# A change to a kernel

A Trainium2 kernel in raw Bass. Each change is traced through the code before it is run; then its result is given, and at the end why.

## The inputs

From the reference program:

~~~python
D_MODEL = 1024
BATCH = 1
SEQ = 1024
DEPTH = 1
DEC_BATCH = 1
DEC_SEQ = 64
PAST_LEN = 2048
CHUNK = 64
SB_HEADS = 16
SB_HEAD_DIM = 64
SB_WIDTH = SB_HEADS * SB_HEAD_DIM
SB_BLOCK = 128
GM_GROUPS = 8
GM_GROUP_DIM = 128
GM_WIDTH = GM_GROUPS * GM_GROUP_DIM
GM_CHUNK = 128
D_FF = 2816
CONV_WIDTH = 3
EPS = 1e-6
IN_WIDTH = 2 * GM_WIDTH + 3 * SB_WIDTH
kernel_name = "hybrid_stream_gmlp_stickbreak_convffn"
_drawn_inputs = setup_inputs
def setup_inputs(seed: int = 0) -> dict:
    key = jax.random.key(seed)
    ks = jax.random.split(key, 32)
    f32 = jnp.float32
    def nrm(k, shape, scale):
        return jax.random.normal(k, shape, f32) * scale
    def gain(k, shape):
        return 1.0 + 0.02 * jax.random.normal(k, shape, f32)
    L = DEPTH
    return {
        "x_prompt": nrm(ks[0], (BATCH, SEQ, D_MODEL), 1.0),
        "x_sample": nrm(ks[1], (DEC_BATCH, DEC_SEQ, D_MODEL), 1.0),
        "cache_sb_k": nrm(ks[2], (L, DEC_BATCH, PAST_LEN, SB_HEADS, SB_HEAD_DIM), 1.0),
        "cache_sb_v": nrm(ks[3], (L, DEC_BATCH, PAST_LEN, SB_HEADS, SB_HEAD_DIM), 1.0),
        "state_ffn_conv": nrm(ks[4], (L, DEC_BATCH, CONV_WIDTH - 1, 2 * D_FF), 1.0),
        "g_pre_mix": gain(ks[5], (L, D_MODEL)),
        "w_in": nrm(ks[6], (L, D_MODEL, IN_WIDTH), D_MODEL ** -0.5),
        "ln_v_g": gain(ks[7], (L, GM_WIDTH)),
        "ln_v_b": nrm(ks[8], (L, GM_WIDTH), 0.02),
        "w_s": nrm(ks[9], (L, GM_GROUPS, GM_CHUNK, GM_CHUNK), 0.5 * GM_CHUNK ** -0.5),
        "b_s": gain(ks[10], (L, GM_GROUPS, GM_CHUNK)),
        "w_gate": nrm(ks[11], (L, D_MODEL, 2 * D_MODEL), D_MODEL ** -0.5),
        "b_gate": nrm(ks[12], (L, 2 * D_MODEL), 0.01),
        "w_branch_a": nrm(ks[13], (L, GM_WIDTH, D_MODEL), GM_WIDTH ** -0.5),
        "w_branch_b": nrm(ks[14], (L, SB_WIDTH, D_MODEL), SB_WIDTH ** -0.5),
        "w_o": nrm(ks[15], (L, D_MODEL, D_MODEL), D_MODEL ** -0.5),
        "g_post_mix": gain(ks[16], (L, D_MODEL)),
        "g_pre_ffn": gain(ks[17], (L, D_MODEL)),
        "w_up": nrm(ks[18], (L, D_MODEL, 2 * D_FF), D_MODEL ** -0.5),
        "w_conv": nrm(ks[19], (L, CONV_WIDTH, 2 * D_FF), CONV_WIDTH ** -0.5),
        "b_conv": nrm(ks[20], (L, 2 * D_FF), 0.02),
        "w_down": nrm(ks[21], (L, D_FF, D_MODEL), D_FF ** -0.5),
        "g_post_ffn": gain(ks[22], (L, D_MODEL)),
    }
def setup_inputs(seed=0):
    import zlib
    import numpy as np
    out = dict(_drawn_inputs(seed))
    spreads = {}
    factors = {'ln_v_g': 22.955,
     'ln_v_b': 24.162,
     'b_s': 5.163,
     'b_gate': 8.0,
     'g_post_mix': 3.481,
     'g_pre_ffn': 2.776,
     'b_conv': 3.462,
     'g_post_ffn': 49.63,
     'cache_sb_k': 3.872}
    for name, (base, spread) in spreads.items():
        noise = np.random.default_rng([zlib.crc32(name.encode()), seed]).standard_normal(out[name].shape)
        drawn = base * np.exp(spread * noise) if base else spread * noise
        out[name] = __import__('jax').numpy.asarray(drawn.astype(out[name].dtype))
    for name, factor in factors.items():
        out[name] = (out[name] * factor).astype(out[name].dtype)
    return out
~~~

## The kernel

This version passes the check below. Parts that the changes do not touch are left out, as marked.

~~~python
import itertools
from contextlib import ExitStack
import concourse.bass as bass
from concourse import mybir
from concourse.alu_op_type import AluOpType as ALU
ACT = mybir.ActivationFunctionType
F32 = mybir.dt.float32
F32R = mybir.dt.float32r
I32 = mybir.dt.int32
P = 128
D = 1024
KT = D // P
SEQ, DEC, PAST = 1024, 64, 2048
# ... lines 14 to 16 left out
FF = 2816
FT = FF // P
GAP = 2
COLS = GAP + SEQ + GAP + DEC
NCH = 3
CH = COLS // NCH
SCOL = GAP + SEQ + GAP
TILES = SEQ // P + 1
SLOT = 1024
FFN_SLOTS = 6
EPS = 1e-6
SCALE = DH ** -0.5
RSQRT_MAGIC = float(0x5F3759DF)
def rows(m):
    return P if m < TILES - 1 else DEC
def col(m):
    return GAP + m * P if m < TILES - 1 else SCOL
class Place:
    def __init__(self, nc, start, size):
        self.nc, self.at, self.end = nc, start, start + size
# ... lines 37 to 55 left out
class Chain:
    def __init__(self, eng, sem, start=0):
        self.eng, self.sem, self.n = eng, sem, start
    def step(self, ins):
        self.n += 1
        ins.then_inc(self.sem, 1)
        self.eng.wait_ge(self.sem, self.n)
class Weights:
# ... lines 64 to 71 left out
        self.raw, self.hi, self.lo = buffers
# ... lines 73 to 90 left out
    def ready(self, pe, n):
        pe.wait_ge(self.split, n * 2 + (self.CREDIT + 2))
def hold(eng, passed):
    eng.sem_inc(passed)
def three_passes(nc, out, stat_hi, stat_lo, mov_hi, mov_lo, first, last):
    nc.tensor.matmul(out, stat_hi, mov_lo, start=first, stop=False)
    nc.tensor.matmul(out, stat_hi, mov_hi, start=False, stop=False)
    return nc.tensor.matmul(out, stat_lo, mov_hi, start=False, stop=last)
def rsqrt_steps(nc, chain, v, y, t, scale):
    vec = nc.vector
    chain.step(vec.tensor_scalar(v, v, scale, EPS, ALU.mult, ALU.add))
    chain.step(vec.tensor_scalar(t.bitcast(I32), v.bitcast(I32), 1, None, ALU.logical_shift_right))
    chain.step(vec.tensor_scalar(y.bitcast(I32), t.bitcast(I32), -1.0, RSQRT_MAGIC, ALU.mult, ALU.add))
    for _ in range(3):
        chain.step(vec.scalar_tensor_tensor(out=t, in0=y, scalar=-0.5, in1=y, op0=ALU.mult, op1=ALU.mult))
        chain.step(vec.tensor_tensor(t, t, v, ALU.mult))
        chain.step(vec.scalar_tensor_tensor(out=y, in0=t, scalar=1.5, in1=y, op0=ALU.add, op1=ALU.mult))
# ... lines 108 to 110 left out
        last = eng.memset(a[:, :, GAP + SEQ:SCOL].bitcast(F32), 0.0)
    return last
PAR = {"b_gate": 0, "b_s": 16, "b_conv": 24, "w_conv0": 128, "w_conv1": 172, "w_conv2": 256,
       "state0": 384, "state1": 428}
MASKED = -1.0e30
class Scratch:
    def __init__(self, nc):
        def dram(name, shape):
            return nc.dram_tensor(name, shape, F32, kind="Internal").ap()
# ... lines 120 to 127 left out
        self.x2 = dram("x2_scratch", (SEQ + DEC, D))
def build_layer(nc, a, o):
# ... lines 130 to 137 left out
    par = small("par", [P, 512])
# ... lines 139 to 154 left out
def feature_part(nc, out, ring, slot, pair, chunk, first=0, count=3 * KT):
    c = slice(chunk * CH, (chunk + 1) * CH)
    for at in range(first, first + count):
# ... lines 158 to 161 left out
        last = nc.tensor.matmul(out[:, 0:CH], stat[:, slot, w], mov[:, k, c], start=(at == 0), stop=(at == 3 * KT - 1))
    return last
def phase_project(nc, a, o, d, ident, par, hT, start, size):
# ... lines 165 to 168 left out
    SLOTS = 3
    WIDE = TILES * P
# ... lines 171 to 177 left out
        return sum(1 for kind in KINDS[:n] if kind in "VKB")
    def splits_before(n):
        return sum(1 for kind in KINDS[:n] if kind in "QKB")
# ... lines 181 to 186 left out
    with ExitStack() as ctx:
        s = Sems(nc, ctx, "p1")
        f = Place(nc, start, size)
        ring = Weights(nc, s, Weights.buffers("p1", SLOTS, f, f))
# ... lines 191 to 194 left out
        hi = [f("p1_hi0", [P, WIDE]), f("p1_hi1", [P, WIDE])]
        lo = [f("p1_lo0", [P, WIDE]), f("p1_lo1", [P, WIDE])]
        tok = [f("p1_tok0", [P, WIDE]), f("p1_tok1", [P, WIDE])]
        par_rows = f("par_rows", [P, 4, P])
        g_row = f("g_pre_row", [P, D])
        lng = f("ln_g_row", [P, D])
        lnb = f("ln_b_row", [P, D])
        junk = f("p1_squares", [P, D])
# ... lines 203 to 205 left out
        ss = f("ss", [P, TILES])
        rstd = f("rstd", [P, TILES])
        tmp = f("rs_tmp", [P, TILES])
# ... lines 209 to 217 left out
        def tiles(buf):
            return buf[:].rearrange("p (m c) -> p m c", c=P)
        with nc.Block() as block:
            @block.sync
            def _(sp):
# ... lines 223 to 283 left out
            def _(pool):
# ... lines 285 to 313 left out
            def _(pe):
# ... lines 315 to 379 left out
            def _(act):
                def square(m):
                    act.wait_ge(s(f"x_ready{m}"), 16)
                    nc.scalar.activation(junk[0:rows(m), :], x_tok[0:rows(m), m, :], ACT.Square,
                                         accum_out=ss[0:rows(m), m:m + 1]).then_inc(s("squares"), 1)
                    act.wait_ge(s("squares"), m + 1)
# ... lines 386 to 401 left out
                def round_off(n):
                    b, kind = n % 2, KINDS[n]
                    if kind == "B":
                        act.wait_ge(s("taken"), 3 * turns_before(n) + 3)
                        src, size = tok[turns_before(n) % 2], WIDE
                    else:
                        act.wait_ge(s("line"), ENDS[n])
                        src, size = line[b], COLS
                    if hi_units(n):
                        act.wait_ge(s(f"hi_stored{b}"), 16 * hi_units(n))
                    if KINDS[n - 2] in "QKB":
                        act.wait_ge(s("lo"), splits_before(n - 2) + 1)
                    nc.scalar.activation(hi[b][:, 0:size].bitcast(F32R), src[:, 0:size], ACT.Copy).then_inc(s("hi"), 1)
                def take(n):
                    t, j = turns_before(n), n % KT
                    for b in range(3):
                        act.wait_ge(s("turned"), 3 * t + b + 1)
                        m0, m1, r = 4 * b, min(4 * b + 4, TILES), rows(4 * b)
                        src = psA[0:r, b, 0:(m1 - m0) * P].rearrange("p (m c) -> p m c", c=P)
                        if KINDS[n] == "V":
                            nc.scalar.activation(v_tok[0:r, m0:m1, j * P:(j + 1) * P], src, ACT.Gelu_apprx_tanh).then_inc(s("taken"), 1)
                            continue
                        if b == 0 and tok_units(t):
                            act.wait_ge(s(f"tok_stored{t % 2}"), 16 * tok_units(t))
                        if b == 0 and KINDS[n - 2] == "B":
                            act.wait_ge(s("lo"), splits_before(n - 2) + 1)
                        nc.scalar.activation(tiles(tok[t % 2])[0:r, m0:m1, :], src, ACT.Copy).then_inc(s("taken"), 1)
# ... lines 429 to 465 left out
            def _(dve):
                ch = Chain(dve, s("dve_chain"))
# ... lines 468 to 511 left out
                for g in range(GROUPS):
# ... lines 513 to 517 left out
                    for t in range(3):
# ... lines 519 to 524 left out
                        bias = bs[:, g, 0:size].unsqueeze(1).to_broadcast([P, count, size])
# ... lines 526 to 529 left out
def phase_prompt_attention(nc, a, d, ident, par, hT, start, size):
# ... lines 531 to 564 left out
    with ExitStack() as ctx:
        s = Sems(nc, ctx, "p4")
        f = Place(nc, start, size)
        ring = Weights(nc, s, Weights.buffers("p4", 2, f, f))
# ... lines 569 to 583 left out
        psD = ctx.enter_context(nc.psum_tensor("p4_psD", [P, 3, 512], F32))
        psY = ctx.enter_context(nc.psum_tensor("p4_psY", [P, 512], F32))
        with nc.Block() as block:
            @block.sync
            def _(sp):
# ... lines 589 to 648 left out
            def _(pool):
# ... lines 650 to 680 left out
            def _(pe):
# ... lines 682 to 759 left out
            def _(act):
# ... lines 761 to 779 left out
                def gate(e):
                    n, c = e // NCH, e % NCH
                    bias = PAR["b_gate"] + (n % 2) * KT + n // 2
# ... lines 783 to 785 left out
                    nc.scalar.activation(gates[:, e % GST, :], psD[:, e % 3, 0:CH], ACT.Sigmoid,
                                         bias=par[:, bias:bias + 1]).then_inc(s("gate"), 1)
# ... lines 788 to 804 left out
            def _(dve):
# ... lines 806 to 833 left out
def phase_sample_attention(nc, a, d, ident, yaT, start, size):
# ... lines 835 to 859 left out
    with ExitStack() as ctx:
        s = Sems(nc, ctx, "p5")
        f = Place(nc, start, size)
        ring = Weights(nc, s, Weights.buffers("p5", 2, f, f))
# ... lines 864 to 883 left out
        psD = ctx.enter_context(nc.psum_tensor("p5_psD", [P, 2, 512], F32))
        psY = ctx.enter_context(nc.psum_tensor("p5_psY", [P, 512], F32))
        halves = (slice(0, DH), slice(DH, P))
        with nc.Block() as block:
            @block.sync
            def _(sp):
# ... lines 890 to 968 left out
            def _(pool):
# ... lines 970 to 1001 left out
            def _(pe):
# ... lines 1003 to 1073 left out
            def _(act):
# ... lines 1075 to 1116 left out
            def _(dve):
# ... lines 1118 to 1183 left out
def phase_merge(nc, a, d, ybT, mgT, rf, rf_size):
    w_b = a["w_branch_b"][0].rearrange("(k p) c -> p k c", p=P)
    SLOTS = 3
    BANKS = 6
# ... lines 1188 to 1192 left out
    with ExitStack() as ctx:
        s = Sems(nc, ctx, "p6")
        f = Place(nc, rf, rf_size)
        ring = Weights(nc, s, Weights.buffers("p6", SLOTS, f, f))
# ... lines 1197 to 1200 left out
        with nc.Block() as block:
            @block.sync
            def _(sp):
# ... lines 1204 to 1224 left out
            def _(pool):
# ... lines 1226 to 1231 left out
            def _(pe):
# ... lines 1233 to 1242 left out
            def _(act):
# ... lines 1244 to 1252 left out
                ready = [0, 0, 0]
# ... lines 1254 to 1265 left out
            def _(dve):
                clear_gaps(nc, nc.vector, *ybT).then_inc(s("gaps"), 1)
                for i, (c, h) in enumerate(LOADS):
                    dve.wait_ge(s("yb_hi"), i + 1)
                    for c0, c1 in SPANS[c]:
                        last = nc.vector.tensor_tensor(ybT[1][:, h * HK:(h + 1) * HK, c0:c1], stage[:, i % 3, :, c0 - c * CH:c1 - c * CH],
                                                       ybT[0][:, h * HK:(h + 1) * HK, c0:c1].bitcast(F32), ALU.subtract)
                    last.then_inc(s("yb_lo"), 1)
                def lo(q):
                    n, c = ORDER[q]
                    dve.wait_ge(s("merged_hi"), q + 1)
                    nc.vector.tensor_tensor(mgT[1][:, n, c * CH:(c + 1) * CH], ta[:, q % BANKS, :],
                                            mgT[0][:, n, c * CH:(c + 1) * CH].bitcast(F32), ALU.subtract).then_inc(s("merged_lo"), 1)
                for q in range(len(ORDER)):
# ... lines 1280 to 1282 left out
                    nc.vector.tensor_tensor(gb[:, b, :], ps[:, b, 0:CH], gb[:, b, :], ALU.mult).then_inc(s("gated"), 1)
                    dve.wait_ge(s("gated"), q + 1)
                    dve.wait_ge(s(f"ta_ready{b}"), 16 * use)
                    nc.vector.tensor_tensor(ta[:, b, :], ta[:, b, :], gb[:, b, :], ALU.add).then_inc(s("merged"), 1)
# ... lines 1287 to 1289 left out
def phase_output(nc, a, ident, mgT, x2_dram, ffn_ring, r0, r0_size, rf, rf_size):
# ... lines 1291 to 1295 left out
    with ExitStack() as ctx:
# ... lines 1297 to 1310 left out
        h2 = f("p7_h2", [P, 2, D])
        junk = f("p7_squares", [P, D])
        own_raw = g("p7_w_raw", [P, RAW - 2, SLOT])
        w_raw = [next_raw[:, 0, :], next_raw[:, 1, :], own_raw[:, 0, :], own_raw[:, 1, :]]
        ss = f("p7_ss", [P, 2, 2])
        rstd = f("p7_rstd", [P, 2, 2])
        tmp = f("p7_tmp", [P, 2, 2])
        ps = ctx.enter_context(nc.psum_tensor("p7_ps", [P, 2, D], F32))
        psT = ctx.enter_context(nc.psum_tensor("p7_psT", [P, 2, KT, P], F32))
        with nc.Block() as block:
            @block.sync
            def _(sp):
# ... lines 1323 to 1332 left out
                sp.dma_start(g_post[:], a["g_post_mix"].to_broadcast([P, D])).then_inc(s("g_ready"), 16)
                sp.dma_start(g_ffn[:], a["g_pre_ffn"].to_broadcast([P, D])).then_inc(s("g_ready"), 16)
                for m in range(TILES):
                    if m >= 2:
                        sp.wait_ge(s("x2_ready"), m - 1)
                    src = a["x_prompt"][0, m * P:(m + 1) * P, :] if m < TILES - 1 else a["x_sample"][0]
                    sp.dma_start(x[0:rows(m), m % 2, :], src).then_inc(s(f"x_ready{m % 2}"), 16)
            @block.gpsimd
            def _(pool):
                for n in range(AHEAD):
                    pool.wait_ge(s(f"next_ready{n}"), 16)
                    nc.gpsimd.tensor_scalar(next_hi[:, n, :], next_raw[:, n, :], 1.0, 0.0, ALU.mult, ALU.add).then_inc(s("next_split"), 1)
                    pool.wait_ge(s("next_split"), 2 * n + 1)
                    nc.gpsimd.tensor_tensor(next_lo[:, n, :], next_raw[:, n, :], next_hi[:, n, :].bitcast(F32),
                                            ALU.subtract).then_inc(s("next_split"), 1)
                for m in range(TILES):
                    pool.wait_ge(s("x2_ready"), m + 1)
                    pool.dma_start(x2_dram[m * P:m * P + rows(m), :], y[0:rows(m), m % 2, :]).then_inc(s(f"x2_stored{m % 2}"), 16)
# ... lines 1351 to 1353 left out
            def _(pe):
                def product(m):
                    for c in range(2):
                        if m >= 2 and c == 0:
                            pe.wait_ge(s("y_scaled"), m - 1)
                        for k in range(KT):
# ... lines 1360 to 1362 left out
                            last = three_passes(
                                nc, ps[0:rows(m), m % 2, c * 512:(c + 1) * 512], mgT[0][:, k, col(m):col(m) + rows(m)],
                                mgT[1][:, k, col(m):col(m) + rows(m)], w_hi[:, slot, at:at + 512],
                                w_lo[:, slot, at:at + 512], k == 0, k == KT - 1)
                    last.then_inc(s("product"), 1)
                def turn(m):
# ... lines 1369 to 1371 left out
                    for k in range(KT):
                        last = nc.tensor.transpose(psT[:, m % 2, k, 0:rows(m)], h2[0:rows(m), m % 2, k * P:(k + 1) * P],
                                                   ident[0:rows(m), 0:rows(m)])
                    last.then_inc(s("h2_turned"), 1)
                product(0)
                product(1)
                for m in range(TILES):
                    if m + 2 < TILES:
                        product(m + 2)
                    turn(m)
            @block.scalar
            def _(act):
                def hi(m):
                    act.wait_ge(s("h2_turned"), m + 1)
                    nc.scalar.activation(h2T[0][:, :, col(m):col(m) + rows(m)], psT[:, m % 2, :, 0:rows(m)],
                                         ACT.Copy).then_inc(s("h2T_hi"), 1)
                for n in range(8):
                    act.wait_ge(s(f"raw_ready{n % RAW}"), 16 * (n // RAW + 1))
                    nc.scalar.activation(w_hi[:, n, :], w_raw[n % RAW], ACT.Copy).then_inc(s("w_hi"), 1)
                act.wait_ge(s("ss_set"), 1)
                for m in range(TILES):
                    r = rows(m)
                    act.wait_ge(s("product"), m + 1)
                    if m >= 2:
                        act.wait_ge(s("h2_ready"), m - 1)
                    nc.scalar.activation(junk[0:r, :], ps[0:r, m % 2, :], ACT.Square,
                                         accum_out=ss[0:r, m % 2, 0:1]).then_inc(s("squares"), 1)
                    act.wait_ge(s("squares"), 2 * m + 1)
                    if m >= LAG:
                        hi(m - LAG)
                    act.wait_ge(s("x2_ready"), m + 1)
                    nc.scalar.activation(junk[0:r, :], y[0:r, m % 2, :], ACT.Square,
                                         accum_out=ss[0:r, m % 2, 1:2]).then_inc(s("squares"), 1)
                    act.wait_ge(s("squares"), 2 * m + 2)
                for m in range(TILES - LAG, TILES):
                    hi(m)
            @block.vector
            def _(dve):
                for n in range(8):
                    dve.wait_ge(s("w_hi"), n + 1)
                    nc.vector.tensor_tensor(w_lo[:, n, :], w_raw[n % RAW], w_hi[:, n, :].bitcast(F32),
                                            ALU.subtract).then_inc(s("w_lo"), 1)
                ch = Chain(dve, s("dve_chain"))
                nc.vector.memset(ss[:], 1.0).then_inc(s("ss_set"), 1)
                ch.step(clear_gaps(nc, nc.vector, *h2T))
                dve.wait_ge(s("g_ready"), 32)
                def lo(m):
                    c = slice(col(m), col(m) + rows(m))
                    dve.wait_ge(s("h2T_hi"), m + 1)
                    nc.vector.tensor_tensor(h2T[1][:, :, c], psT[:, m % 2, :, 0:rows(m)], h2T[0][:, :, c].bitcast(F32),
                                            ALU.subtract).then_inc(s("h2T_lo"), 1)
                for m in range(TILES):
                    r, b = rows(m), m % 2
                    dve.wait_ge(s("squares"), 2 * m + 1)
                    rsqrt_steps(nc, ch, ss[0:r, b, 0:1], rstd[0:r, b, 0:1], tmp[0:r, b, 0:1], 1.0 / D)
                    if m >= 2:
                        dve.wait_ge(s(f"x2_stored{b}"), 16 * (m // 2))
                    nc.vector.scalar_tensor_tensor(out=y[0:r, b, :], in0=ps[0:r, b, :], scalar=rstd[0:r, b, 0:1],
                                                   in1=g_post[0:r, :], op0=ALU.mult, op1=ALU.mult).then_inc(s("y_scaled"), 1)
                    dve.wait_ge(s("y_scaled"), m + 1)
                    dve.wait_ge(s(f"x_ready{b}"), 16 * (m // 2 + 1))
                    nc.vector.tensor_tensor(y[0:r, b, :], y[0:r, b, :], x[0:r, b, :], ALU.add).then_inc(s("x2_ready"), 1)
                    if m >= LAG:
                        lo(m - LAG)
                    dve.wait_ge(s("squares"), 2 * m + 2)
                    rsqrt_steps(nc, ch, ss[0:r, b, 1:2], rstd[0:r, b, 1:2], tmp[0:r, b, 1:2], 1.0 / D)
                    if m >= 2:
                        dve.wait_ge(s("h2_turned"), m - 1)
                    nc.vector.scalar_tensor_tensor(out=h2[0:r, b, :], in0=y[0:r, b, :], scalar=rstd[0:r, b, 1:2],
                                                   in1=g_ffn[0:r, :], op0=ALU.mult, op1=ALU.mult).then_inc(s("h2_ready"), 1)
                for m in range(TILES - LAG, TILES):
                    lo(m)
def phase_ffn(nc, a, o, ident, par, h2T, x2_dram, ffn_ring, ffn_ring_end, r0, r0_size, rf, rf_size):
    w_up = a["w_up"][0].rearrange("(k p) c -> p k c", p=P)
    w_down = a["w_down"][0].rearrange("(f p) c -> f p c", p=P)
    SHARES = 2 * TILES
    CHUNKS = 2 * NCH
# ... lines 1449 to 1455 stand in the diff
        r_ = Place(nc, r0, r0_size)
        ring = Weights(nc, s, ffn_ring)
        acc = r_("p8_acc", [P, TILES, D])
        hid_hi = r_("p8_hid_hi", [P, COLS], F32R)
# ... lines 1460 to 1470 stand in the diff
        junk = nc.alloc_sbuf_tensor_at("p8_squares", [P, D], F32, offset=r1 + (TILES + 1) * D * 4)
# ... lines 1472 to 1477 stand in the diff
            return (b * SHARES + n) % BANKS
# ... lines 1479 to 1488 stand in the diff
                def step(f, b, first):
                    for kind in range(AHEAD if first else 0, 3):
                        src = (w_up[:, :, bass.ds(f * P + kind * FF, P)] if kind < 2
# ... lines 1492 to 1507 stand in the diff
            @block.gpsimd
            def _(pool):
                def step(f, b, first):
                    for kind in range(AHEAD if first else 0, 3):
                        if kind < 2:
                            pool.wait_ge(s("up"), f * CHUNKS + (kind + 1) * NCH)
                        else:
                            pool.wait_ge(s("share"), f * SHARES + SHARES)
# ... lines 1516 to 1531 stand in the diff
                    ring.ready(pe, f * 3 + kind)
                    slot = 3 * b + kind
                    for c in range(NCH):
                        pe.wait_ge(s("up_taken"), f * CHUNKS + (kind * NCH + c + 1))
                        cols = slice(c * CH, (c + 1) * CH)
                        for k in range(KT):
                            w = slice(k * P, (k + 1) * P)
                            last = three_passes(nc, psU[:, up_bank(b, kind, c), 0:CH], ring.hi[:, slot, w], ring.lo[:, slot, w],
                                                h2T[0][:, k, cols], h2T[1][:, k, cols], k == 0, k == KT - 1)
                        last.then_inc(s("up"), 1)
                def down(f, b):
                    ring.ready(pe, f * 3 + 2)
                    pe.wait_ge(s("hid_lo"), f + 2)
                    slot = 3 * b + 2
                    for m in range(TILES):
                        r, c = rows(m), slice(col(m), col(m) + rows(m))
                        for h in range(2):
                            n = 2 * m + h
                            pe.wait_ge(s("added"), f * SHARES + (n + 1))
                            w = slice(h * 512, (h + 1) * 512)
                            three_passes(nc, psD[0:r, share_bank(b, n), :], hid_hi[:, c], hid_lo[:, c], ring.hi[:, slot, w],
                                         ring.lo[:, slot, w], True, True).then_inc(s("share"), 1)
                def step(f, b, first):
                    up(f, b, 0)
# ... lines 1556 to 1564 stand in the diff
                    last = nc.tensor.transpose(psU[0:2 * FT, 0, j * P:(j + 1) * P], tails[:, j, :], ident[:, :])
# ... lines 1566 to 1571 stand in the diff
                            n = kind * NCH + c
                            act.wait_ge(s("up"), f * CHUNKS + (n + 1 + 2 * CHUNKS))
                            if c == 0:
                                act.wait_ge(s("conv"), f * 2 + (kind + 1))
                            nc.scalar.activation(x[kind][:, c * CH:(c + 1) * CH], psU[:, up_bank(b, kind, c), 0:CH],
                                                 ACT.Copy).then_inc(s("up_taken"), 1)
                        act.wait_ge(s("up_taken"), f * CHUNKS + (n + 1 + BANKS))
                        if kind == 0:
                            act.wait_ge(s("hid_lo"), f + 1)
                        else:
                            act.wait_ge(s("hid"), f + 1)
                        at = kind * FT
                        nc.scalar.activation(cv[kind][:, GAP:COLS], x[kind][:, GAP:COLS], ACT.Identity,
                                             scale=par[:, bass.ds(f + (PAR["w_conv2"] + at), 1)],
                                             bias=par[:, bass.ds(f + (PAR["b_conv"] + at), 1)]).then_inc(s("conv_begun"), 1)
                        if kind == 0:
                            act.wait_ge(s("conv"), f * 2 + 3)
                            nc.scalar.activation(cv[0][:, GAP:COLS], cv[0][:, GAP:COLS], ACT.Gelu_apprx_tanh).then_inc(s("gelu"), 1)
# ... lines 1590 to 1601 stand in the diff
                for j in range(4):
                    dst = o["new_conv_prompt" if j < 2 else "new_conv_sample"][0, 0, j % 2].rearrange("(t c) -> t c", c=P)
                    act.dma_start(dst, tail_rows[:, j, :]).then_inc(s("tails_stored"), 16)
# ... lines 1605 to 1612 stand in the diff
                            dve.wait_ge(s("share"), f * SHARES + (n + 1 + 2 * SHARES))
                            nc.vector.tensor_tensor(acc[0:r, m, w], psD[0:r, share_bank(b, n), :], acc[0:r, m, w],
                                                    ALU.add).then_inc(s("added"), 1)
                def convolve(f, kind):
                    at, xk, ck = kind * FT, x[kind], cv[kind]
                    dve.wait_ge(s("conv_begun"), f * 2 + (kind + 1))
                    nc.vector.tensor_copy(tails[:, 0:2, bass.ds(f + at, 1)], xk[:, GAP + SEQ - 2:GAP + SEQ].unsqueeze(2))
                    nc.vector.tensor_copy(tails[:, 2:4, bass.ds(f + at, 1)], xk[:, LAST - 2:LAST].unsqueeze(2)).then_inc(s("tails"), 1)
                    nc.vector.tensor_copy(xk[:, GAP + SEQ:SCOL].unsqueeze(2), state[:, :, bass.ds(f + at, 1)]).then_inc(s("history"), 1)
                    dve.wait_ge(s("history"), f * 2 + (kind + 1))
                    for j in (1, 0):
                        ins = nc.vector.scalar_tensor_tensor(
                            out=ck[:, GAP:COLS], in0=xk[:, j:COLS - GAP + j],
                            scalar=par[:, bass.ds(f + (PAR[f"w_conv{j}"] + at), 1)], in1=ck[:, GAP:COLS],
                            op0=ALU.mult, op1=ALU.add)
                        if j:
                            ins.then_inc(s("conv_half"), 1)
                            dve.wait_ge(s("conv_half"), f * 2 + (kind + 1))
                    ins.then_inc(s("conv"), 1)
                def step(f, b, first):
                    if not first:
                        add_share(f - 1, 1 - b)
                    convolve(f, 0)
                    convolve(f, 1)
                    dve.wait_ge(s("gelu"), f + 1)
                    dve.wait_ge(s("conv"), f * 2 + 4)
                    nc.vector.tensor_tensor(cv[0][:, GAP:COLS], cv[0][:, GAP:COLS], cv[1][:, GAP:COLS], ALU.mult).then_inc(s("hid"), 1)
# ... lines 1640 to 1645 stand in the diff
                dve.sem_inc(s("added"), BANKS)
# ... lines 1647 to 1667 stand in the diff
_OUTS = [("y_prompt", (1, SEQ, D)), ("y_sample", (1, DEC, D)),
         ("new_sb_k_prompt", (1, 1, SEQ, HEADS, DH)), ("new_sb_v_prompt", (1, 1, SEQ, HEADS, DH)),
         ("new_conv_prompt", (1, 1, 2, 2 * FF)),
         ("new_sb_k_sample", (1, 1, DEC, HEADS, DH)), ("new_sb_v_sample", (1, 1, DEC, HEADS, DH)),
         ("new_conv_sample", (1, 1, 2, 2 * FF)), ("new_gmlp_v_sample", (1, 1, DEC, D))]
def kernel(**inputs):
    import numpy as _np
    import concourse.bacc as _bacc
    from concourse import mybir as _mybir
    from concourse.bass_utils import run_bass_kernel_spmd as _run
    nc = _bacc.Bacc("TRN2", target_bir_lowering=False, num_devices=1)
    arrays, ins, outs = {}, {}, {}
    for name in _INS:
        v = _np.ascontiguousarray(inputs[name])
        arrays[f"in_{name}"] = v
        ins[name] = nc.dram_tensor(f"in_{name}", v.shape, _mybir.dt.from_np(v.dtype), kind="ExternalInput").ap()
    for name, shape in _OUTS:
        outs[name] = nc.dram_tensor(f"out_{name}", shape, _mybir.dt.float32, kind="ExternalOutput").ap()
    build_layer(nc, ins, outs)
    r = _run(nc, [arrays], core_ids=[0])
    return tuple(r.results[0][f"out_{name}"] for name, _ in _OUTS)
~~~

## The check

Each version is built for the chip and then run in the instruction-level simulator with its race detector on. The run must end, and the outputs must be finite and agree with the reference within bounds. A version can fail by a data race, a semaphore race, a deadlock, NaN or inf, wrong values, a read of memory that it has not written, or a refusal by the build. The simulator fills memory that was never written with NaN and refuses most reads of bytes that still belong to an earlier tile.

## Change 1, to the kernel above

~~~diff
--- before.py
+++ after.py
@@ -1449,7 +1449,9 @@
     BANKS = 4
     LAST = SCOL + DEC
     AHEAD = Weights.AHEAD
-    EARLY = 6
+    GROUP = 3
+    DIRECT = TILES - GROUP
+    HID_NEEDED = [max(c for c in range(NCH) if c * CH < col(m) + rows(m)) + 1 for m in range(TILES)]
     with ExitStack() as ctx:
         s = Sems(nc, ctx, "p8")
         f_ = Place(nc, ffn_ring_end, rf + rf_size - ffn_ring_end)
@@ -1460,11 +1462,12 @@
         hid_lo = r_("p8_hid_lo", [P, COLS], F32R)
         x = [r_("p8_up_gate", [P, COLS]), r_("p8_up_val", [P, COLS])]
         cv = [r_("p8_conv_gate", [P, COLS]), f_("p8_conv_val", [P, COLS])]
+        last_hi = r_("p8_last_hi", [P, COLS], F32R)
+        last_lo = r_("p8_last_lo", [P, COLS], F32R)
         tails = f_("p8_tails", [P, 4, 2 * FT])
         tail_rows = f_("p8_tail_rows", [2 * FT, 4, P])
         ss = r_("p8_ss", [P, TILES])
         rstd = r_("p8_rstd", [P, TILES])
-        tmp = r_("p8_tmp", [P, TILES])
         r1 = r0 + r0_size
         x2 = nc.alloc_sbuf_tensor_at("p8_x2", [P, TILES, D], F32, offset=r1)
         g_row = nc.alloc_sbuf_tensor_at("p8_g_row", [P, D], F32, offset=r1 + TILES * D * 4)
@@ -1472,6 +1475,8 @@
         psU = ctx.enter_context(nc.psum_tensor("p8_psU", [P, BANKS, 512], F32))
         psD = ctx.enter_context(nc.psum_tensor("p8_psD", [P, BANKS, 512], F32))
         state = par[:, PAR["state0"]:PAR["state0"] + 4 * FT].rearrange("p (j t) -> p j t", j=2)
+        mean, half = psU[:, 1, 0:TILES], psU[:, 1, 16:16 + TILES]
+        normed = psU[:, 2:4, :].rearrange("p b c -> p (b c)")
         def up_bank(b, kind, c):
             return (b * CHUNKS + kind * NCH + c) % BANKS
         def share_bank(b, n):
@@ -1479,10 +1484,13 @@
         def bodies(eng, step, tail):
             step(0, 0, True)
             step(1, 1, False)
-            with eng.Fori(1, FT // 2) as i:
+            with eng.Fori(1, FT // 2 - 1) as i:
                 step(i * 2, 0, False)
                 step(i * 2 + 1, 1, False)
+            step(FT - 2, 0, False)
             tail(FT - 1, 1)
+        def chunk(c):
+            return slice(GAP if c == 0 else c * CH, (c + 1) * CH)
         with nc.Block() as block:
             @block.sync
             def _(sp):
@@ -1492,16 +1500,13 @@
                                else w_down[bass.ds(f, 1), :, :].rearrange("o p (k c) -> (o p) k c", k=KT))
                         ring.load(sp, f * 3 + kind, (3 * b + kind) % 2, src, KT)
                 ring.start_ahead(sp)
-                bodies(sp, step, lambda f, b: None)
+                bodies(sp, step, lambda f, b: step(f, b, False))
                 sp.wait_ge(s("up"), CHUNKS * (FT + 2))
                 sp.dma_start(g_row[:], a["g_post_ffn"].to_broadcast([P, D])).then_inc(s("g_ready"), 16)
                 for m in range(TILES):
-                    sp.dma_start(x2[0:rows(m), m, :], x2_dram[m * P:m * P + rows(m), :]).then_inc(s("x2_ready"), 16)
-                for m in (0, 1, 6, 2, 7, 3, 8, 4, 5):
-                    if m < EARLY:
-                        sp.wait_ge(s("dve_added"), m + 1)
-                    else:
-                        sp.wait_ge(s("pool_added"), m - EARLY + 1)
+                    sp.dma_start(x2[0:rows(m), m, :], x2_dram[m * P:m * P + rows(m), :]).then_inc(s(f"x2_ready{m // GROUP}"), 16)
+                for m in range(TILES):
+                    sp.wait_ge(s("finished"), m + 1)
                     dst = o["y_prompt"][0, m * P:(m + 1) * P, :] if m < TILES - 1 else o["y_sample"][0]
                     sp.dma_start(dst, x2[0:rows(m), m, :]).then_inc(s("stored"), 16)
                 sp.wait_ge(s("stored"), 16 * TILES)
@@ -1516,16 +1521,12 @@
                         n = 3 * b + kind
                         ring.split_one(pool, f * 3 + kind, (f - b) * 3 // 2 + n // 2, n, n % 2)
                 ring.start_pool(pool, AHEAD)
-                bodies(pool, step, lambda f, b: None)
+                bodies(pool, step, lambda f, b: step(f, b, False))
                 pool.wait_ge(s("g_ready"), 16)
-                for m in range(EARLY):
+                for m in range(TILES):
                     pool.wait_ge(s("squares"), m + 1)
                     nc.gpsimd.tensor_tensor(acc[0:rows(m), m, :], acc[0:rows(m), m, :], g_row[0:rows(m), :],
                                             ALU.mult).then_inc(s("times_g"), 1)
-                for n, m in enumerate(range(EARLY, TILES)):
-                    pool.wait_ge(s("scaled"), n + 1)
-                    nc.gpsimd.tensor_tensor(x2[0:rows(m), m, :], x2[0:rows(m), m, :], acc[0:rows(m), m, :],
-                                            ALU.add).then_inc(s("pool_added"), 1)
             @block.tensor
             def _(pe):
                 def up(f, b, kind):
@@ -1556,9 +1557,26 @@
                     if not first:
                         down(f - 1, 1 - b)
                     up(f, b, 1)
+                def last(f, b):
+                    up(f, b, 0)
+                    up(f, b, 1)
+                    ring.ready(pe, f * 3 + 2)
+                    pe.wait_ge(s("hid_lo"), f + 1)
+                    for m in range(TILES):
+                        r, c = rows(m), slice(col(m), col(m) + rows(m))
+                        pe.wait_ge(s("last_lo"), HID_NEEDED[m])
+                        for h in range(2):
+                            n = 2 * m + h
+                            pe.wait_ge(s("added"), (f - 1) * SHARES + (n + 1))
+                            w = slice(h * 512, (h + 1) * 512)
+                            out = psD[0:r, share_bank(1 - b, n), :]
+                            three_passes(nc, out, hid_hi[:, c], hid_lo[:, c], ring.hi[:, 5 - 3 * b, w], ring.lo[:, 5 - 3 * b, w],
+                                         True, False)
+                            three_passes(nc, out, last_hi[:, c], last_lo[:, c], ring.hi[:, 3 * b + 2, w], ring.lo[:, 3 * b + 2, w],
+                                         False, True).then_inc(s("share"), 1)
                 pe.sem_inc(s("up"), 2 * CHUNKS)
                 pe.sem_inc(s("share"), 2 * SHARES)
-                bodies(pe, step, down)
+                bodies(pe, step, last)
                 pe.wait_ge(s("up_taken"), CHUNKS * FT + BANKS)
                 pe.wait_ge(s("tails"), 2 * FT)
                 for j in range(4):
@@ -1566,6 +1584,55 @@
                 last.then_inc(s("tails_turned"), 1)
             @block.scalar
             def _(act):
+                def take(f, b, kind, c):
+                    n = kind * NCH + c
+                    act.wait_ge(s("up"), f * CHUNKS + (n + 1 + 2 * CHUNKS))
+                    if c == 0:
+                        act.wait_ge(s("conv"), f * 2 + (kind + 1))
+                    nc.scalar.activation(x[kind][:, c * CH:(c + 1) * CH], psU[:, up_bank(b, kind, c), 0:CH],
+                                         ACT.Copy).then_inc(s("up_taken"), 1)
+                    return f * CHUNKS + (n + 1 + BANKS)
+                def begin(f, kind, cols):
+                    at = kind * FT
+                    return nc.scalar.activation(cv[kind][:, cols], x[kind][:, cols], ACT.Identity,
+                                                scale=par[:, bass.ds(f + (PAR["w_conv2"] + at), 1)],
+                                                bias=par[:, bass.ds(f + (PAR["b_conv"] + at), 1)])
+                def last(f, b):
+                    def value(c):
+                        act.wait_ge(s("up_taken"), take(f, b, 1, c))
+                        if c == 0:
+                            act.wait_ge(s("hid"), f + 1)
+                        begin(f, 1, chunk(c)).then_inc(s("last_begun"), 1)
+                    def round_off(c):
+                        act.wait_ge(s("last_hid"), c + 1)
+                        nc.scalar.activation(last_hi[:, chunk(c)], cv[0][:, chunk(c)], ACT.Copy).then_inc(s("last_hi"), 1)
+                    for c in range(NCH):
+                        taken = take(f, b, 0, c)
+                    act.wait_ge(s("up_taken"), taken)
+                    act.wait_ge(s("hid_lo"), f + 1)
+                    begin(f, 0, slice(GAP, COLS)).then_inc(s("conv_begun"), 1)
+                    value(0)
+                    act.wait_ge(s("conv"), f * 2 + 3)
+                    nc.scalar.activation(cv[0][:, GAP:COLS], cv[0][:, GAP:COLS], ACT.Gelu_apprx_tanh).then_inc(s("gelu"), 1)
+                    value(1)
+                    round_off(0)
+                    value(2)
+                    round_off(1)
+                    round_off(2)
+                def square(m):
+                    act.wait_ge(s("added"), (FT - 2) * SHARES + (2 * m + 2 + BANKS))
+                    nc.scalar.activation(junk[0:rows(m), :], acc[0:rows(m), m, :], ACT.Square,
+                                         accum_out=ss[0:rows(m), m:m + 1]).then_inc(s("squares"), 1)
+                    act.wait_ge(s("squares"), m + 1)
+                    if m % GROUP == GROUP - 1:
+                        nc.scalar.activation(mean[:, m - GROUP + 1:m + 1], ss[:, m - GROUP + 1:m + 1], ACT.Copy).then_inc(s("mean"), 1)
+                def scaled(m):
+                    r = rows(m)
+                    act.wait_ge(s("rstd"), m // GROUP + 1)
+                    act.wait_ge(s("times_g"), m + 1)
+                    if m:
+                        act.wait_ge(s("finished"), m)
+                    nc.scalar.activation(normed[0:r, :], acc[0:r, m, :], ACT.Copy, scale=rstd[0:r, m:m + 1]).then_inc(s("scaled"), 1)
                 def step(f, b, first):
                     for kind in range(2):
                         for c in range(NCH):
@@ -1590,12 +1657,11 @@
                     act.wait_ge(s("hid"), f + 2)
                     nc.scalar.activation(hid_hi[:, GAP:COLS], cv[0][:, GAP:COLS], ACT.Copy).then_inc(s("hid_hi"), 1)
                 act.sem_inc(s("up_taken"), BANKS)
-                bodies(act, step, lambda f, b: None)
+                bodies(act, step, last)
                 for m in range(TILES):
-                    act.wait_ge(s("added"), (FT - 1) * SHARES + (2 * m + 2 + BANKS))
-                    nc.scalar.activation(junk[0:rows(m), :], acc[0:rows(m), m, :], ACT.Square,
-                                         accum_out=ss[0:rows(m), m:m + 1]).then_inc(s("squares"), 1)
-                    act.wait_ge(s("squares"), m + 1)
+                    square(m)
+                    if m >= GROUP:
+                        scaled(m - GROUP)
                 act.wait_ge(s("tails_turned"), 1)
                 nc.scalar.activation(tail_rows[:], psU[0:2 * FT, 0, :].rearrange("p (j c) -> p j c", j=4), ACT.Copy).then_inc(s("tail_rows"), 1)
                 act.wait_ge(s("tail_rows"), 1)
@@ -1605,8 +1671,8 @@
                 act.wait_ge(s("tails_stored"), 16 * 4)
             @block.vector
             def _(dve):
-                def add_share(f, b):
-                    for m in range(TILES):
+                def add_share(f, b, tiles=range(TILES)):
+                    for m in tiles:
                         for h in range(2):
                             n, r = 2 * m + h, rows(m)
                             w = slice(h * 512, (h + 1) * 512)
@@ -1640,6 +1706,54 @@
                     dve.wait_ge(s("hid_hi"), f + 1)
                     nc.vector.tensor_tensor(hid_lo[:, GAP:COLS], cv[0][:, GAP:COLS], hid_hi[:, GAP:COLS].bitcast(F32),
                                             ALU.subtract).then_inc(s("hid_lo"), 1)
+                def last(f, b):
+                    convolve(f, 0)
+                    at = FT
+                    for c in range(NCH):
+                        cols = chunk(c)
+                        dve.wait_ge(s("last_begun"), c + 1)
+                        if c == NCH - 1:
+                            nc.vector.tensor_copy(tails[:, 0:2, bass.ds(f + at, 1)], x[1][:, GAP + SEQ - 2:GAP + SEQ].unsqueeze(2))
+                            nc.vector.tensor_copy(tails[:, 2:4, bass.ds(f + at, 1)], x[1][:, LAST - 2:LAST].unsqueeze(2)).then_inc(s("tails"), 1)
+                            nc.vector.tensor_copy(x[1][:, GAP + SEQ:SCOL].unsqueeze(2), state[:, :, bass.ds(f + at, 1)]).then_inc(s("history"), 1)
+                            dve.wait_ge(s("history"), f * 2 + 2)
+                        for j in (1, 0):
+                            ins = nc.vector.scalar_tensor_tensor(
+                                out=cv[1][:, cols], in0=x[1][:, cols.start - GAP + j:cols.stop - GAP + j],
+                                scalar=par[:, bass.ds(f + (PAR[f"w_conv{j}"] + at), 1)], in1=cv[1][:, cols],
+                                op0=ALU.mult, op1=ALU.add)
+                            ins.then_inc(s("last_conv"), 1)
+                            dve.wait_ge(s("last_conv"), 2 * c + 2 - j)
+                        if c == 0:
+                            dve.wait_ge(s("gelu"), f + 1)
+                        nc.vector.tensor_tensor(cv[0][:, cols], cv[0][:, cols], cv[1][:, cols], ALU.mult).then_inc(s("last_hid"), 1)
+                        dve.wait_ge(s("last_hi"), c + 1)
+                        nc.vector.tensor_tensor(last_lo[:, cols], cv[0][:, cols], last_hi[:, cols].bitcast(F32),
+                                                ALU.subtract).then_inc(s("last_lo"), 1)
+                def normalise(g):
+                    c = slice(GROUP * g, GROUP * g + GROUP)
+                    dve.wait_ge(s("mean"), g + 1)
+                    v, t, y = mean[:, c], half[:, c], rstd[:, c]
+                    ch.step(nc.vector.tensor_scalar(v, v, 1.0 / D, EPS, ALU.mult, ALU.add))
+                    ch.step(nc.vector.tensor_scalar(t.bitcast(I32), v.bitcast(I32), 1, None, ALU.logical_shift_right))
+                    ch.step(nc.vector.tensor_scalar(y.bitcast(I32), t.bitcast(I32), -1.0, RSQRT_MAGIC, ALU.mult, ALU.add))
+                    ch.step(nc.vector.tensor_scalar(v, v, -0.5, 0.0, ALU.mult, ALU.add))
+                    for _ in range(3):
+                        ch.step(nc.vector.tensor_tensor(t, v, y, ALU.mult))
+                        ch.step(nc.vector.tensor_tensor(t, t, y, ALU.mult))
+                        ch.step(nc.vector.scalar_tensor_tensor(out=y, in0=t, scalar=1.5, in1=y, op0=ALU.add, op1=ALU.mult))
+                    dve.sem_inc(s("rstd"), 1)
+                def finish(m):
+                    r = rows(m)
+                    dve.wait_ge(s(f"x2_ready{m // GROUP}"), 16 * GROUP)
+                    if m < DIRECT:
+                        dve.wait_ge(s("scaled"), m + 1)
+                        nc.vector.tensor_tensor(x2[0:r, m, :], normed[0:r, :], x2[0:r, m, :], ALU.add).then_inc(s("finished"), 1)
+                        return
+                    dve.wait_ge(s("times_g"), m + 1)
+                    dve.wait_ge(s("rstd"), m // GROUP + 1)
+                    nc.vector.scalar_tensor_tensor(out=x2[0:r, m, :], in0=acc[0:r, m, :], scalar=rstd[0:r, m:m + 1],
+                                                   in1=x2[0:r, m, :], op0=ALU.mult, op1=ALU.add).then_inc(s("finished"), 1)
                 dve.sem_inc(s("conv"), 2)
                 dve.sem_inc(s("hid"), 1)
                 dve.sem_inc(s("hid_lo"), 1)
@@ -1647,21 +1761,18 @@
                 nc.vector.memset(acc[:], 0.0)
                 nc.vector.memset(ss[:], 1.0).then_inc(s("acc_clear"), 1)
                 dve.wait_ge(s("acc_clear"), 1)
-                bodies(dve, step, add_share)
-                dve.wait_ge(s("squares"), TILES)
+                bodies(dve, step, last)
                 ch = Chain(dve, s("dve_chain"))
-                rsqrt_steps(nc, ch, ss[:], rstd[:], tmp[:], 1.0 / D)
-                dve.wait_ge(s("x2_ready"), 16 * TILES)
-                dve.wait_ge(s("g_ready"), 16)
-                for m in (0, 6, 1, 7, 2, 8, 3, 4, 5):
-                    r = rows(m)
-                    if m < EARLY:
-                        dve.wait_ge(s("times_g"), m + 1)
-                        nc.vector.scalar_tensor_tensor(out=x2[0:r, m, :], in0=acc[0:r, m, :], scalar=rstd[0:r, m:m + 1],
-                                                       in1=x2[0:r, m, :], op0=ALU.mult, op1=ALU.add).then_inc(s("dve_added"), 1)
-                    else:
-                        nc.vector.scalar_tensor_tensor(out=acc[0:r, m, :], in0=acc[0:r, m, :], scalar=rstd[0:r, m:m + 1],
-                                                       in1=g_row[0:r, :], op0=ALU.mult, op1=ALU.mult).then_inc(s("scaled"), 1)
+                for m in range(TILES):
+                    add_share(FT - 2, 0, (m,))
+                    if m % GROUP == 0 and m:
+                        normalise(m // GROUP - 1)
+                    if m > GROUP:
+                        finish(m - GROUP - 1)
+                finish(DIRECT - 1)
+                normalise(TILES // GROUP - 1)
+                for m in range(DIRECT, TILES):
+                    finish(m)
 _INS = ["x_prompt", "x_sample", "cache_sb_k", "cache_sb_v", "state_ffn_conv", "g_pre_mix", "w_in", "ln_v_g", "ln_v_b",
         "w_s", "b_s", "w_gate", "b_gate", "w_branch_a", "w_branch_b", "w_o", "g_post_mix", "g_pre_ffn", "w_up",
         "w_conv", "b_conv", "w_down", "g_post_ffn"]
~~~

### Trace

1. Diff in order.
- Constants: `EARLY` is replaced by `GROUP = 3`, `DIRECT = 6` and `HID_NEEDED`.
- SBUF: adds `last_hi`, `last_lo` (4368 B each per partition) in `r_`, drops `tmp`.
- PSUM views: `mean` and `half` in psU bank 1, `normed` over banks 2 and 3.
- `bodies`: loop one trip shorter, explicit `step(FT - 2, 0, False)`, tail takes f=21, b=1.
- SP: three `x2_ready` semaphores; stores follow `finished`. Pool: `times_g` for all nine tiles.
- PE `last`: joint down product of f=20 and 21. ACT: `take`, `begin`, `last`, `square`, `scaled`. DVE: `add_share` by tile, `last`, `normalise`, `finish`.

2. Loop coverage. `Fori(1, 10)` gives i=1..9, so f=2..19; then f=20 with b=0 and f=21 with b=1. SP and pool pass `step(f, b, False)` as tail, so block 21's weights are still loaded. Pool's kind 2 for f=21 waits share >= 21*18+18 = 396. Share starts at 36 and stands at 36+18*20 = 396 after down(19), which PE issues inside step 20. No cycle there.

3. PE `last(21, 1)`. `hid_lo` starts at 1; `f + 1` = 22 is reached by block 20's low part. Slots are `5 - 3 * b` = 2 (block 20) and `3 * b + 2` = 5 (block 21). Could slot 2 be overwritten first? Its next user would be block 22, which does not exist. `ring.ready` for 65 covers the later load; the insides of the ring are left out.

4. Does the joint accumulation keep its partial sums? The first call passes `True, False`, the second `False, True`; only the very first matmul has start set, and each n owns a whole bank `share_bank(0, n)` = n%4. The Trainium skill's PSUM page says a later matmul without the first flag adds where the bit is set. Two sets of three passes add up properly.

5. Share and added counts. PE waits added >= 360+n+1. Added starts at 4, so n=0 needs 357 adds, all from add_share(19, 1) in DVE step 20. At n=4 it needs 361, meaning `add_share(20, 0, (0,))` half 0. DVE's wait there is share >= 360+1+36 = 397, which PE reaches at n=0. At n=17 it waits 378, that is 374 adds, through n=13. `square(m)` waits 360+2m+6, exactly both halves of tile m. Counts agree.

6. ACT/DVE handshake for block 21. ACT takes gate chunks after conv >= 43, begins the gate after hid_lo 22, and `conv_begun` reaches 43, which `convolve(21, 0)` awaits. `value(0)` waits conv 44 inside `take` and hid 22. Gelu waits conv 45 = 2+43, produced by convolve(21, 0). DVE chunk 0 needs last_begun 1 and gelu 22, then last_hi 1. ACT reaches `round_off(0)` after `value(1)`, which needs only PE. Chunk 1 needs last_hi 2, after `value(2)`; chunk 2 needs last_hi 3. No circular wait.

7. Does a value chunk read untaken x columns? Chunks are 2:364, 364:728, 728:1092. The taps of chunk 1 read 363:727 and 362:726, all taken by `last_begun` 2. Chunk 2 reads from 726; columns 1026:1028 are replaced by history after ACT's third `begin`, with history = 44 awaited. ACT meanwhile writes only later columns of x[1] and cv[1]. `last_conv` waits are 1,2 / 3,4 / 5,6, matching the increments. Tails reach 42+1+1 = 44, PE's `2 * FT`.

8. `HID_NEEDED`: tile 1 ends at 258, giving 1; tile 2 spans 258:386, giving 2; tile 4 ends at 642, giving 2; tile 5 ends at 770, giving 3; tile 8 ends at 1092, giving 3. Every column PE reads is covered by a counted `last_lo`, which itself follows `last_hi`.

9. Bank 1 is the suspicious place: can ACT write `mean` for the next group while DVE uses `half` or `mean` in the same bank? The skill makes a collision out of any two engines on one bank and quadrant. normalise(0) runs after add_share of tile 3, each operation awaited through `ch.step`. ACT's second mean follows square(5), which needs tile 5's adds, later in DVE order. normalise(1) at m=6 precedes tile 8's adds, before the third mean. normalise(2) awaits mean 3. Ordered throughout. PE's tail transposes use bank 0 only, after up_taken 136.

10. Operands in `normalise`: `tensor_tensor(t, v, y)` has v in PSUM and y in SBUF; `(t, t, y)` likewise; the fused step has t in PSUM and y in SBUF. One PSUM tensor input each, 4-byte outputs. Arithmetic: v becomes -v/2 after the shift, t = -v*y*y/2, y = (t+1.5)*y. Correct Newton steps. `ss` was set to 1.0, so rows 64:128 of tile 8 are finite, and `mean` is filled on all partitions before the read. `half` is written by the shift first.

11. `normed` (banks 2 and 3). scaled(m) waits rstd, `times_g` m+1 and finished m; finish(m) waits scaled m+1. Run: ACT square 3, scaled 0; DVE add 4, finish 0; ACT square 4, scaled 1 (finished 1); DVE add 5, finish 1; at m=6 normalise(1) needs mean 2, issued after square 5 and before scaled 2, so it is there; then finish 2. At the end finish(4) at m=8, scaled(5) after finished 5, finish(5), normalise(2), finish 6..8 directly. No deadlock, and a single PSUM input in the add. ACT's own earlier takes emptied those banks.

12. Pool's in-place acc multiply waits `squares` m+1, so the square reads the raw acc; scaled and finish read it after `times_g`. The three loads of a group count to the full 48, the only value waited on. Stores go in the order DVE increments `finished`.

13. Space: `r_` holds acc 36864, seven COLS buffers 30576, ss and rstd 72, together 67512 B. `r0_size` is left out, so the fit cannot be closed. `ACT.Copy` with a per-partition scale matches the skill's account of scale as a pointer operand.

14. Weighing: no fault was found in counts, banks or operands. The riskiest new access is `mean`/`half` shared in bank 1, closed by `act.wait_ge(s("added"), ...)` in `square` together with `ch.step`. What remains open is the unseen size of r0. The forecast is a pass.

Verdict before the run: it passes the check (chance of passing: 83 in 100).

### Result

The version passed the check. It also gave the right result on a Trainium2 chip.

## Why change 1 passed

A near version failed with a semaphore race:

~~~text
SemaphoreRace: DVE (I-19786) waits for semaphore $106 p8_x2_ready >= 16, which can be met by SP (I-17149) (incremented it to 16) and also by SP (I-17157) (incremented it to 144): on hardware the wait may pass after either.
~~~

From that version to this one:

~~~diff
--- before.py
+++ after.py
@@ -1505,5 +1505,5 @@
                 sp.dma_start(g_row[:], a["g_post_ffn"].to_broadcast([P, D])).then_inc(s("g_ready"), 16)
                 for m in range(TILES):
-                    sp.dma_start(x2[0:rows(m), m, :], x2_dram[m * P:m * P + rows(m), :]).then_inc(s("x2_ready"), 16)
+                    sp.dma_start(x2[0:rows(m), m, :], x2_dram[m * P:m * P + rows(m), :]).then_inc(s(f"x2_ready{m // GROUP}"), 16)
                 for m in range(TILES):
                     sp.wait_ge(s("finished"), m + 1)
@@ -1746,5 +1746,5 @@
                 def finish(m):
                     r = rows(m)
-                    dve.wait_ge(s("x2_ready"), 16 * (m + 1))
+                    dve.wait_ge(s(f"x2_ready{m // GROUP}"), 16 * GROUP)
                     if m < DIRECT:
                         dve.wait_ge(s("scaled"), m + 1)
~~~

The easiest thing to break was the reload of x2. Nine DMAs fill `x2` with no wait between them, and `finish(m)` now consumes them tile by tile.

The near version counted all nine on one semaphore and waited `16 * (m + 1)`. Its message says the wait for `p8_x2_ready >= 16` can be met by SP (I-17149), which brought it to 16, and also by SP (I-17157), which brought it to 144 = 9 × 16. I-17157 is likely the ninth load and the wait likely that of `finish(0)`. The Trainium skill's DMA page gives the reason: a DMA's sixteen increments arrive from engines that finish independently, so with DMAs in flight on one semaphore a partial count does not say which data landed.

Here `s(f"x2_ready{m // GROUP}")` gives each three loads their own semaphore, and `16 * GROUP` = 48 is the whole of what those loads add. No other increment can stand in, and 48 means all three tiles are in. The kernel before the change used one semaphore safely because it waited `16 * TILES` = 144, again the full total.

The PSUM scratch also holds: `mean` and `half` in bank 1 are ordered through `added`, `mean` and `ch.step`, and `normed` through `scaled` and `finished`.

The trace in hindsight. The forecast was right. Step 12 closed the risk that the near version shows: three loads, 48, "the only value waited on". It took one sentence there, while step 14 ranked the bank 1 sharing as riskiest; that risk was real and steps 9 to 11 close it.

One clause is false: step 5 has the 357 adds come "all from add_share(19, 1)", but that call makes 18 adds, so it supplies only the last 15 of the 357 and the earlier blocks the other 342; the count and the conclusion stand. The recount gives 396 for pool's last share wait, 357, 361 and 374 adds, conv 43 to 45, tails 44, and 67512 B.

The pass settles the doubt of step 13, the unseen `r0_size`: the buffers fit. Step 3 leaned on the left-out body of the ring for the weights of blocks 20 and 21; the pass shows no fault there.

To carry over. When one wait for a whole batch of DMAs is split into waits per tile, check that each wait asks for the full total of the loads issued on its semaphore, or that each load sharing it that the wait does not count has its increments ordered after the wait or after the increments that the wait counts.
